# A change to a kernel

A Trainium2 kernel in Tile for eight cores. Each change is traced through the code before it is run; then its result is given, and at the end why.

## The inputs

From the reference program:

~~~python
D_MODEL = 1024
BATCH = 1
SEQ = 1024
DEPTH = 1
MIX_WIDTH = D_MODEL
POOL_CH = D_MODEL // 4
POOL_GROUPS = 4
POOL_GROUP_DIM = POOL_CH // POOL_GROUPS
POOL_WINDOWS = (2, 4, 8, 16)
CONV_CH = D_MODEL // 4
DW_CONV_LEN = 31
MEM_TOKENS = 256
MEM_HEADS = 4
MEM_CH = D_MODEL // 2
MEM_HEAD_DIM = MEM_CH // MEM_HEADS
IN_PROJ_WIDTH = POOL_CH + 2 * CONV_CH + MEM_CH
N_EXPERTS = 64
TOP_K = 8
EXPERT_DIM = D_MODEL // 4
SHARED_DIM = D_MODEL // 4
ROUTED_SCALE = 2.5
MOE_BLOCK = 128
LN_EPS = 1e-5
DEEPNORM_ALPHA = float((2 * DEPTH) ** 0.25)
DEEPNORM_BETA = float((8 * DEPTH) ** -0.25)
kernel_name = "hymba_pool_conformer_memattn_moe_deepnorm"
_drawn_inputs = setup_float32
def setup_float32(seed: int = 0) -> dict:
    key = jax.random.key(0)
    ks = jax.random.split(key, 26)
    f32 = jnp.float32
    nrm = lambda k, shape, scale: jax.random.normal(k, shape, f32) * scale
    L = DEPTH
    return {
        "x": nrm(ks[0], (BATCH, SEQ, D_MODEL), 1.0),
        "mem": nrm(ks[1], (BATCH, MEM_TOKENS, D_MODEL), 1.0),
        "w_in": nrm(ks[2], (L, D_MODEL, IN_PROJ_WIDTH), D_MODEL ** -0.5),
        "w_pool": nrm(ks[3], (L, POOL_GROUPS, POOL_GROUP_DIM, POOL_GROUP_DIM), POOL_GROUP_DIM ** -0.5),
        "pool_scale": 1.0 + nrm(ks[4], (L, POOL_CH), 0.02),
        "w_dw": nrm(ks[5], (L, DW_CONV_LEN, CONV_CH), DW_CONV_LEN ** -0.5),
        "b_dw": nrm(ks[6], (L, CONV_CH), 0.02),
        "conv_norm_g": 1.0 + nrm(ks[7], (L, CONV_CH), 0.02),
        "conv_norm_b": nrm(ks[8], (L, CONV_CH), 0.02),
        "w_kv": nrm(ks[9], (L, D_MODEL, 2 * MEM_CH), D_MODEL ** -0.5),
        "w_out": nrm(ks[10], (L, MIX_WIDTH, D_MODEL), MIX_WIDTH ** -0.5 * DEEPNORM_BETA),
        "ln1_g": 1.0 + nrm(ks[11], (L, D_MODEL), 0.02),
        "ln1_b": nrm(ks[12], (L, D_MODEL), 0.02),
        "w_router": nrm(ks[13], (L, D_MODEL, N_EXPERTS), D_MODEL ** -0.5),
        "router_bias": nrm(ks[14], (L, N_EXPERTS), 0.01),
        "w_gate": nrm(ks[15], (L, N_EXPERTS, D_MODEL, EXPERT_DIM), D_MODEL ** -0.5),
        "w_up": nrm(ks[16], (L, N_EXPERTS, D_MODEL, EXPERT_DIM), D_MODEL ** -0.5),
        "w_down": nrm(ks[17], (L, N_EXPERTS, EXPERT_DIM, D_MODEL), EXPERT_DIM ** -0.5 * DEEPNORM_BETA),
        "w_gate_sh": nrm(ks[18], (L, D_MODEL, SHARED_DIM), D_MODEL ** -0.5),
        "w_up_sh": nrm(ks[19], (L, D_MODEL, SHARED_DIM), D_MODEL ** -0.5),
        "w_down_sh": nrm(ks[20], (L, SHARED_DIM, D_MODEL), SHARED_DIM ** -0.5 * DEEPNORM_BETA),
        "ln2_g": 1.0 + nrm(ks[21], (L, D_MODEL), 0.02),
        "ln2_b": nrm(ks[22], (L, D_MODEL), 0.02),
        "mem_norm_g": 1.0 + nrm(ks[23], (D_MODEL,), 0.02),
        "mem_norm_b": nrm(ks[24], (D_MODEL,), 0.02),
    }
def setup_float32(seed=0):
    import zlib
    import numpy as np
    out = dict(_drawn_inputs(seed))
    spreads = {}
    factors = {'pool_scale': 10.256,
     'b_dw': 3.132,
     'conv_norm_g': 12.042,
     'conv_norm_b': 11.91,
     'ln2_g': 20.662,
     'ln2_b': 21.341,
     'mem_norm_g': 8.0,
     'mem_norm_b': 10.68}
    for name, (base, spread) in spreads.items():
        noise = np.random.default_rng([zlib.crc32(name.encode()), seed]).standard_normal(out[name].shape)
        drawn = base * np.exp(spread * noise) if base else spread * noise
        out[name] = __import__('jax').numpy.asarray(drawn.astype(out[name].dtype))
    for name, factor in factors.items():
        out[name] = (out[name] * factor).astype(out[name].dtype)
    return out
def setup_inputs():
    return {k: jnp.asarray(v).astype(jnp.bfloat16) for k, v in setup_float32(0).items()}
~~~

## The kernel

This version passes the check below. Parts that the changes do not touch are left out, as marked.

~~~python
import numpy as np
import ml_dtypes
import concourse.bass as bass
from concourse import mybir
F32 = mybir.dt.float32
F16 = mybir.dt.float16
BF = mybir.dt.bfloat16
U32 = mybir.dt.uint32
I32 = mybir.dt.int32
ALU = mybir.AluOpType
ACTF = mybir.ActivationFunctionType
AX = mybir.AxisListType
ALL8 = ("core_a", "core_b", "hbm")
# ... lines 14 to 31 stand in the diff
        t0 = 128 * c
        for g, w in enumerate((2, 4, 8, 16)):
            lo = w // 2
            hi = w - 1 - lo
            for t in range(128):
                a, b = max(t0 + t - lo, 0), min(t0 + t + hi + 1, 1024)
                for s in range(a, b):
# ... lines 39 to 42 left out
                    elif r < 0:
                        p16[c, r + 16, 512 + g * 128 + t] = v
                    else:
                        p16[c, r - 128 + 16, 512 + g * 128 + t] = v
        for j in range(8):
            p16[c, 8 * c + j, 1024 + j] = 1.0
        p32[c, 0:16, 0] = 0.0 if c == 0 else 1.0
# ... lines 50 to 55 stand in the diff
    return c16, p16, p32, cbf
def kernel(tc, ins, outs):
    nc = tc.nc
    x, mem = ins["x"], ins["mem"]
    out = outs[0]
    V, S, G, T, SP = nc.vector, nc.scalar, nc.gpsimd, nc.tensor, nc.sync
# ... lines 62 to 66 left out
    pid = SP.partition_id()
    from contextlib import ExitStack
    with ExitStack() as es:
        dram = es.enter_context(tc.tile_pool(name="dram", bufs=1, space=bass.MemoryType.DRAM))
        cp = es.enter_context(tc.sbuf_pool(name="cp", bufs=1))
        wp = es.enter_context(tc.sbuf_pool(name="wp", bufs=1))
        pt = es.enter_context(tc.psum_pool(name="pt", bufs=2))
        pm = es.enter_context(tc.psum_pool(name="pm", bufs=3))
        pa = es.enter_context(tc.psum_pool(name="pa", bufs=3))
        def PT(shape, dt=F16):
            return pt.tile(shape, dt, name="t", tag="t")
        def PM(shape, dt=F32):
            return pm.tile(shape, dt, name="m", tag="m")
# ... lines 80 to 102 stand in the diff
        V.memset(pw[:], -0.5)
# ... lines 104 to 115 stand in the diff
            cng = ap.tile([128, 256], BF, name="cng")
            cnb = ap.tile([128, 256], BF, name="cnb")
            wpl = ap.tile([128, 2, 128], BF, name="wpl")
            ln1g = ap.tile([128, 1024], BF, name="ln1g")
            ln1b = ap.tile([128, 1024], BF, name="ln1b")
            wr = ap.tile([128, 8, 64], BF, name="wr")
            rb = ap.tile([128, 64], BF, name="rb")
            V.memset(vecs[:], 0.0)
            V.memset(wpl[:], 0.0)
            SP.dma_start(out=cbf[:], in_=cbfd[:, :])
            SP.dma_start(out=mem_sb[:], in_=mem[0].rearrange("(t p) d -> p t d", p=128))
            SP.dma_start(out=vecs[0:8, :], in_=ins["mem_norm_g"][:].rearrange("(k p) -> k p", p=128))
            SP.dma_start(out=vecs[8:16, :], in_=ins["mem_norm_b"][:].rearrange("(k p) -> k p", p=128))
            SP.dma_start(out=vecs[16:18, :], in_=ins["pool_scale"][0].rearrange("(k p) -> k p", p=128))
            SP.dma_start(out=wkv[:], in_=ins["w_kv"][0].rearrange("(k p) c -> p k c", p=128))
            SP.dma_start(out=wdw[:], in_=ins["w_dw"][0])
            SP.dma_start(out=x_sb[:], in_=x[0, bass.ds(pid * 128, 128), :])
            SP.dma_start(out=xh[0:16, :], in_=x[0, bass.ds((pid * 128 + 1008) % 1024, 16), :])
            SP.dma_start(out=xh[16:32, :], in_=x[0, bass.ds((pid * 128 + 128) % 1024, 16), :])
            SP.dma_start(out=p32[:], in_=p32d[bass.ds(pid, 1), :, :].rearrange("o p f -> p (o f)"))
            SP.dma_start(out=c16[:], in_=c16d[:, :])
            win_v = ins["w_in"][0].rearrange("(k p) c -> p k c", p=128)
            SP.dma_start(out=win[:, :, 256:768], in_=win_v[:, :, 256:768])
            SP.dma_start(out=win[:, :, 0:256], in_=win_v[:, :, 0:256])
            SP.dma_start(out=win[:, :, 768:1280], in_=win_v[:, :, 768:1280])
            SP.dma_start(out=p16[:], in_=p16d[bass.ds(pid, 1), :, :].rearrange("o p f -> p (o f)"))
            SP.dma_start(out=bdw[:], in_=ins["b_dw"][0:1, :])
            for g in range(4):
                r0 = 64 * (g % 2)
                SP.dma_start(out=wpl[r0:r0 + 64, g // 2, r0:r0 + 64], in_=ins["w_pool"][0, g])
            SP.dma_start(out=cng[:], in_=ins["conv_norm_g"][0:1, :].to_broadcast([128, 256]))
            SP.dma_start(out=cnb[:], in_=ins["conv_norm_b"][0:1, :].to_broadcast([128, 256]))
            SP.dma_start(out=wout[:], in_=ins["w_out"][0].rearrange("(k p) c -> p k c", p=128))
            SP.dma_start(out=ln1g[:], in_=ins["ln1_g"][0:1, :].to_broadcast([128, 1024]))
            SP.dma_start(out=ln1b[:], in_=ins["ln1_b"][0:1, :].to_broadcast([128, 1024]))
            SP.dma_start(out=wr[:], in_=ins["w_router"][0].rearrange("(k p) c -> p k c", p=128))
            SP.dma_start(out=rb[:], in_=ins["router_bias"][0:1, :].to_broadcast([128, 64]))
# ... lines 153 to 160 stand in the diff
            def load_expert(ev, wgt, wdt):
# ... lines 162 to 177 stand in the diff
                    for t in range(2):
                        T.transpose(ps[:, k, 128 * t:128 * t + 128],
# ... lines 180 to 188 stand in the diff
            st = PM([128, 512])
            for k in range(8):
                T.matmul(st[:, 0:256], onesbf, memT[:, k, :], start=(k == 0), stop=(k == 7))
            for k in range(8):
                T.matmul(st[:, 256:512], onesbf, sq[:, k, :], start=(k == 0), stop=(k == 7))
            cb = PM([128, 2])
            for k in range(8):
                T.matmul(cb[:, 0:1], gwh[:, k, :], onesbf[:, 0:1], start=(k == 0), stop=False)
            for k in range(8):
                T.matmul(cb[:, 0:1], gwl[:, k, :], onesbf[:, 0:1], start=False, stop=(k == 7))
            for k in range(8):
                T.matmul(cb[:, 1:2], wkv[:, k, :], vT[:, 8 + k:9 + k], start=(k == 0), stop=(k == 7))
            kvp = PM([128, 256])
            for k in range(8):
# ... lines 203 to 230 stand in the diff
            ps = PT([128, 8, 128], BF)
            for k in range(8):
                T.transpose(ps[:, k, :], x_sb[:, k * 128:(k + 1) * 128], ibf)
            V.tensor_copy(xT[:, :, 16:144], ps[:])
            ps = PT([128, 8, 32], BF)
            for k in range(8):
                T.transpose(ps[:, k, :], xh[:, k * 128:(k + 1) * 128], ibf[0:32, 0:32])
            V.tensor_copy(xT[:, :, 0:16], ps[:, :, 0:16])
            V.tensor_copy(xT[:, :, 144:160], ps[:, :, 16:32])
            S.copy(xhT[:], ps[:])
            wps = PT([128, 2, 32], BF)
            for ct in range(2):
# ... lines 243 to 249 stand in the diff
            glu = ap.tile([128, 2, 160], F16, name="glu")
            for ct in range(2):
                va = PM([128, 160])
                vg = PM([128, 160])
                for k in range(8):
                    T.matmul(vg[:], win[:, k, 512 + ct * 128:640 + ct * 128], xT[:, k, :], start=(k == 0), stop=(k == 7))
                for k in range(8):
                    T.matmul(va[:], win[:, k, 256 + ct * 128:384 + ct * 128], xT[:, k, :], start=(k == 0), stop=(k == 7))
                th = ap.tile([128, 160], F32, name="th", tag="th", bufs=2)
                S.activation(th[:], vg[:], ACTF.Tanh, scale=0.5)
                V.scalar_tensor_tensor(glu[:, ct, :], th[:], 1.0, va[:], ALU.add, ALU.mult)
            cv = PA([128, 256])
            for ct in range(2):
                o = cv[:, ct * 128:(ct + 1) * 128]
                T.matmul(o, onesbf[0:1, :], bdw[:, ct * 128:(ct + 1) * 128], start=True, stop=False)
                for k in range(31):
                    T.matmul(o, glu[:, ct, k + 1:k + 129], diag[:, ct, k, :], start=False, stop=(k == 30))
            mxT = ap.tile([128, 8, 128], F16, name="mxT")
            def ln_stats(src_list, name):
                st6 = ap.tile([128, len(src_list), 6], F32, name="st6" + name)
                mv = ap.tile([128, 4], F32, name="mv" + name)
                for i, s_ in enumerate(src_list):
                    V.bn_stats(st6[:, i, :], s_)
                V.bn_aggr(mv[:, 0:2], st6[:].rearrange("p a b -> p (a b)"))
                V.tensor_scalar(mv[:, 2:3], mv[:, 1:2], EPS, None, ALU.add)
# ... lines 275 to 284 stand in the diff
            ps = PT([128, 2, 128])
            for ct in range(2):
                T.transpose(ps[:, ct, :], yc[:, ct * 128:(ct + 1) * 128], ident)
            V.tensor_scalar(mxT[:, 2:4, :], ps[:], 0.5, None, ALU.mult)
            uo = ap.tile([128, 256], F16, name="uo")
            uh = ap.tile([32, 256], F16, name="uh")
            up = PM([128, 256])
            for k in range(8):
                T.matmul(up[:], xT[:, k, 16:144], win[:, k, 0:256], start=(k == 0), stop=(k == 7))
            S.copy(uo[:], up[:])
            up2 = PM([32, 256])
            for k in range(8):
                T.matmul(up2[:], xhT[:, k, :], win[:, k, 0:256], start=(k == 0), stop=(k == 7))
            S.copy(uh[:], up2[:])
            dps = PM([128, 4, 128])
# ... lines 300 to 303 left out
            dT = ap.tile([128, 2, 128], F16, name="dT")
            for g in range(4):
                r0 = 64 * (g % 2)
                S.copy(dT[r0:r0 + 64, g // 2, :], dps[r0:r0 + 64, g, :])
            yp = PM([128, 2, 128])
            for c in range(2):
                T.matmul(yp[:, c, :], wpl[:, c, :], dT[:, c, :], start=True, stop=True)
            for c in range(2):
                V.tensor_scalar(mxT[:, c, :], yp[:, c, :], vT[:, 16 + c:17 + c], None, ALU.mult)
            qps = PM([128, 4, 128])
            for h in range(4):
                for k in range(8):
                    T.matmul(qps[:, h, :], win[:, k, 768 + h * 128:896 + h * 128], xT[:, k, 16:144], start=(k == 0), stop=(k == 7))
            qh = ap.tile([128, 4, 128], F16, name="qh")
# ... lines 318 to 324 stand in the diff
                    T.transpose(ps[:, 2 * h + t, :], kvg[:, 4 + h, 128 * t:128 * t + 128], ident)
            V.tensor_copy(vsb[:], ps[:].rearrange("p (h t) d -> p h t d", h=4))
            sc_ = 128.0 ** -0.5
# ... lines 328 to 336 stand in the diff
                    h = 2 * hp + hh
                    o = sp_[:, hh, :]
                    T.matmul(o, qh[:, h, :], kvg[:, h, 0:256], start=True, stop=False)
                    T.matmul(o, qh[:, h, :], kvg[:, h, 256:512], start=False, stop=False)
                    T.matmul(o, ql[:, h, :], kvg[:, h, 0:256], start=False, stop=True)
                V.tensor_reduce(nm[:, 2 * hp:2 * hp + 2], sp_[:], AX.X, ALU.max)
                V.tensor_scalar(nm[:, 2 * hp:2 * hp + 2], nm[:, 2 * hp:2 * hp + 2], -sc_, None, ALU.mult)
                for hh in range(2):
                    h = 2 * hp + hh
                    S.activation(pe[:, h, :], sp_[:, hh, :], ACTF.Exp, bias=nm[:, h:h + 1], scale=sc_, accum_out=den[:, h:h + 1])
                V.reciprocal(rden[:, 2 * hp:2 * hp + 2], den[:, 2 * hp:2 * hp + 2])
                for hh in range(2):
                    h = 2 * hp + hh
                    V.tensor_scalar(pn[:, h, :], pe[:, h, :], rden[:, h:h + 1], None, ALU.mult)
                ps = PT([128, 4, 128])
                for hh in range(2):
                    for t in range(2):
                        T.transpose(ps[:, 2 * hh + t, :], pn[:, 2 * hp + hh, 128 * t:128 * t + 128], ident)
                V.tensor_copy(pTs[:, 2 * hp:2 * hp + 2], ps[:].rearrange("p (h t) d -> p h t d", h=2))
            ops = PM([128, 4, 128])
            for h in range(4):
# ... lines 358 to 364 stand in the diff
                    T.matmul(mp[:], mxT[:, c, :], wout[:, c, n * 512:(n + 1) * 512], start=(c == 0), stop=(c == 7))
                V.scalar_tensor_tensor(r1[:, n * 512:(n + 1) * 512], x_sb[:, n * 512:(n + 1) * 512], ALPHA, mp[:], ALU.mult, ALU.add)
# ... lines 367 to 419 stand in the diff
            P1 = bp.tile([64, 1024], F16, name="P1")
# ... lines 421 to 519 stand in the diff
                inc = cc.remote_dma_broadcast_einops(rec[:], part[0:1024, :], remote_sem=cc.sems[0], rearrange="R (S p) f -> S p R f")
                cc.wait_inc(cc.sems[0], inc, acquire=[rec[:]])
            r2 = fp.tile([128, 1024], F32, name="r2")
            for n in range(2):
                f = PA([128, 512])
# ... lines 525 to 528 left out
                V.scalar_tensor_tensor(r2[:, n * 512:(n + 1) * 512], x1[:, n * 512:(n + 1) * 512], ALPHA, f[:], ALU.mult, ALU.add)
# ... lines 530 to 534 left out
            V.tensor_scalar(mv[:, 2:3], mv[:, 1:2], EPS, None, ALU.add)
            rstd_of(mv[:, 3:4], mv[:, 2:3], 1)
# ... lines 537 to 540 left out
            with tc.collective(replica_groups=GROUPS, shared_outs=[oall[:]], sems=1) as cc:
                inc = cc.remote_dma_broadcast_einops(oall[:], ob[:], remote_sem=cc.sems[0], repeat="R p f -> S p R f")
                cc.wait_inc(cc.sems[0], inc, acquire=[oall[:]])
            SP.dma_start(out=out[0].rearrange("(r p) f -> p r f", p=128), in_=oall[:])
~~~

## The check

Each version is built for the chip and then run in the instruction-level simulator with its race detector on. The run must end, and the outputs must be finite and agree with the reference within bounds. A version can fail by a data race, a semaphore race, a deadlock, NaN or inf, wrong values, a read of memory that it has not written, or a refusal by the build. The simulator fills memory that was never written with NaN and refuses most reads of bytes that still belong to an earlier tile. Tile gives a tile its slot at its first write; tiles of one tag take their slots in the order in which the code first writes them, while other ready work may be reordered; a deadlock over slots is found when the kernel is built.

## Change 1, to the kernel above

~~~diff
--- before.py
+++ after.py
@@ -14,18 +14,22 @@
 GROUPS = [list(range(8))]
 ALPHA = float(2 ** 0.25)
 EPS = 1e-5
-NPOS = 16
+CAP = 192
+HC = 96
+NX = 6
+NP = 8 + NX
 def input_shard_spec():
     return {"w_kv": (None, None, ALL8)}
 def _consts():
-    c16 = np.zeros((128, 512), np.float16)
+    c16 = np.zeros((128, 544), np.float16)
     c16[:, 0:128] = np.eye(128)
-    c16[:, 128:256] = np.arange(128)[None, :] + 1
-    c16[:, 256:384] = 128.0
-    c16[0:64, 384:448] = np.triu(np.ones((64, 64)), 1)
-    c16[0:64, 448] = np.arange(64)
-    c16[:, 456:464] = np.arange(8)[None, :] * 128 + np.arange(128)[:, None] + 1
-    c16[:, 464:465] = 1.0
+    c16[:, 128:320] = np.arange(CAP)[None, :] + 1
+    c16[:, 320:448] = CAP
+    c16[0:64, 448:512] = np.triu(np.ones((64, 64)), 1)
+    c16[0:64, 512] = np.arange(64)
+    c16[:, 513] = 1.0
+    c16[:, 520:528] = np.arange(8)[None, :] * 128 + np.arange(128)[:, None] + 1
+    c16[:, 528:533] = (np.arange(5)[None, :] + 1) * CAP
     p16 = np.zeros((8, 128, 1032), np.float16)
     p32 = np.zeros((8, 128, 16), np.float32)
     for c in range(8):
@@ -50,6 +54,7 @@
         p32[c, 16:32, 0] = 0.0 if c == 7 else 1.0
         p32[c, :, 1:9] = 8 * np.arange(8)[None, :] + c
         p32[c, :, 9] = 1024 + np.arange(128) + 1
+        p32[c, :, 10] = 1024 + HC + np.arange(128) + 1
     cbf = np.zeros((128, 256), ml_dtypes.bfloat16)
     cbf[:, 0:128] = np.eye(128)
     cbf[:, 128:256] = 1.0
@@ -80,23 +85,23 @@
         def PA(shape, dt=F32):
             return pa.tile(shape, dt, name="a", tag="a")
         xall = dram.tile([1024, 1024], F16, name="xall")
-        part = dram.tile([1152, 1024], BF, name="part")
-        c16 = cp.tile([128, 512], F16, name="c16")
+        part = dram.tile([1216, 1024], BF, name="part")
+        c16 = cp.tile([128, 544], F16, name="c16")
         cbf = cp.tile([128, 256], BF, name="cbf")
         p16 = cp.tile([128, 1032], F16, name="p16")
         p32 = cp.tile([128, 16], F32, name="p32")
         x1 = cp.tile([128, 1024], F16, name="x1")
         zero = cp.tile([128, 1024], BF, name="zero")
-        pw = cp.tile([128, 256], F32, name="pw")
-        wg_e = wp.tile([128, 4, 8, 512], BF, name="wg_e")
-        wd_e = wp.tile([128, 4, 2, 1024], BF, name="wd_e")
+        pw = cp.tile([128, 4], F32, name="pw")
+        wg_e = wp.tile([128, 6, 8, 512], BF, name="wg_e")
+        wd_e = wp.tile([128, 6, 2, 1024], BF, name="wd_e")
         wg_s = wp.tile([128, 8, 512], BF, name="wg_s")
         wd_s = wp.tile([128, 2, 1024], BF, name="wd_s")
         hTs = cp.tile([128, 2, 128], F16, name="hTs")
         ln2g = cp.tile([128, 1024], BF, name="ln2g")
         ln2b = cp.tile([128, 1024], BF, name="ln2b")
         ident = c16[:, 0:128]
-        iota1 = c16[:, 128:256]
+        iota1 = c16[:, 128:320]
         ibf = cbf[:, 0:128]
         onesbf = cbf[:, 128:256]
         V.memset(zero[:], 0.0)
@@ -104,12 +109,18 @@
         def rstd_of(dst, var_ap, n):
             G.tensor_tensor(dst, var_ap, pw[:, 0:n], ALU.pow)
         with tc.sbuf_pool(name="ap", bufs=1) as ap:
-            mem_sb = ap.tile([128, 2, 1024], BF, name="mem_sb")
-            wkv = ap.tile([128, 8, 128], BF, name="wkv")
+            win = ap.tile([128, 8, 1280], BF, name="win")
+            diag = ap.tile([128, 2, 31, 128], BF, name="diag")
             vecs = ap.tile([32, 128], BF, name="vecs")
+            vT = ap.tile([128, 32], BF, name="vT")
+            kvg = ap.tile([128, 8, 512], F16, name="kvg")
+            kvs = ap.tile([128, 512], F16, name="kvs")
+            mstk = ExitStack()
+            m1 = mstk.enter_context(tc.sbuf_pool(name="m1", bufs=1))
+            mem_sb = m1.tile([128, 2, 1024], BF, name="mem_sb")
+            wkv = m1.tile([128, 8, 128], BF, name="wkv")
             x_sb = ap.tile([128, 1024], BF, name="x_sb")
             xh = ap.tile([32, 1024], BF, name="xh")
-            win = ap.tile([128, 8, 1280], BF, name="win")
             wout = ap.tile([128, 8, 1024], BF, name="wout")
             wdw = ap.tile([31, 256], BF, name="wdw")
             bdw = ap.tile([1, 256], BF, name="bdw")
@@ -153,8 +164,6 @@
             SP.dma_start(out=wg_s[:, :, 0:256], in_=ins["w_gate_sh"][0].rearrange("(k p) c -> p k c", p=128))
             SP.dma_start(out=wg_s[:, :, 256:512], in_=ins["w_up_sh"][0].rearrange("(k p) c -> p k c", p=128))
             SP.dma_start(out=wd_s[:], in_=ins["w_down_sh"][0].rearrange("(k p) c -> p k c", p=128))
-            for i in range(9):
-                SP.dma_start(out=part[128 * i:128 * (i + 1), :], in_=zero[:])
             wgd = ins["w_gate"][0].rearrange("e (k p) c -> p e k c", p=128)
             wud = ins["w_up"][0].rearrange("e (k p) c -> p e k c", p=128)
             wdd = ins["w_down"][0].rearrange("e (k p) c -> p e k c", p=128)
@@ -162,16 +171,20 @@
                 SP.dma_start(out=wgt[:, :, 0:256], in_=wgd[:, bass.ds(ev, 1), :, :].rearrange("p o k c -> p (o k) c"))
                 SP.dma_start(out=wgt[:, :, 256:512], in_=wud[:, bass.ds(ev, 1), :, :].rearrange("p o k c -> p (o k) c"))
                 SP.dma_start(out=wdt, in_=wdd[:, bass.ds(ev, 1), :, :].rearrange("p o k c -> p (o k) c"))
-            for e in range(4):
+            for e in range(6):
                 load_expert(pid * 8 + e, wg_e[:, e], wd_e[:, e])
+                if e == 0:
+                    for i in range(4):
+                        SP.dma_start(out=part[256 * i:256 * (i + 1), :].rearrange("(a p) f -> p a f", p=128), in_=zero[:].unsqueeze(1).to_broadcast([128, 2, 1024]))
+                    SP.dma_start(out=part[1024:1152, :], in_=zero[:])
+                    SP.dma_start(out=part[1152:1216, :], in_=zero[0:64, :])
             SP.dma_start(out=ln2g[:], in_=ins["ln2_g"][0:1, :].to_broadcast([128, 1024]))
             SP.dma_start(out=ln2b[:], in_=ins["ln2_b"][0:1, :].to_broadcast([128, 1024]))
             vps = PT([128, 32], BF)
             T.transpose(vps[:], vecs[:], ibf[0:32, 0:32])
-            vT = ap.tile([128, 32], BF, name="vT")
             V.tensor_copy(vT[:], vps[:])
-            memT = ap.tile([128, 8, 256], BF, name="memT")
-            sq = ap.tile([128, 8, 256], F16, name="sq")
+            memT = m1.tile([128, 8, 256], BF, name="memT")
+            sq = m1.tile([128, 8, 256], F16, name="sq")
             for q in range(2):
                 ps = PT([128, 4, 256], BF)
                 for k in range(4):
@@ -180,9 +193,9 @@
                                     mem_sb[:, t, (4 * q + k) * 128:(4 * q + k + 1) * 128], ibf)
                 V.tensor_copy(memT[:, 4 * q:4 * q + 4, :], ps[:])
                 S.activation(sq[:, 4 * q:4 * q + 4, :], ps[:], ACTF.Square, scale=1.0 / 16.0)
-            prod = ap.tile([128, 8, 128], F32, name="prod")
-            gwh = ap.tile([128, 8, 128], F16, name="gwh")
-            gwl = ap.tile([128, 8, 128], F16, name="gwl")
+            prod = m1.tile([128, 8, 128], F32, name="prod")
+            gwh = m1.tile([128, 8, 128], F16, name="gwh")
+            gwl = m1.tile([128, 8, 128], F16, name="gwl")
             V.tensor_tensor(prod[:], wkv[:], vT[:, 0:8].unsqueeze(2).to_broadcast([128, 8, 128]), ALU.mult)
             V.tensor_copy(gwh[:], prod[:])
             V.tensor_tensor(gwl[:], prod[:], gwh[:], ALU.subtract)
@@ -203,28 +216,30 @@
                 T.matmul(kvp[:], gwh[:, k, :], memT[:, k, :], start=(k == 0), stop=False)
             for k in range(8):
                 T.matmul(kvp[:], gwl[:, k, :], memT[:, k, :], start=False, stop=(k == 7))
-            mu = ap.tile([128, 256], F32, name="mu")
-            msq = ap.tile([128, 256], F32, name="msq")
-            var = ap.tile([128, 256], F32, name="var")
-            rsm = ap.tile([128, 256], F32, name="rsm")
+            mu = m1.tile([128, 256], F32, name="mu")
+            msq = m1.tile([128, 256], F32, name="msq")
+            var = m1.tile([128, 256], F32, name="var")
+            rsm = var
             cbs = ap.tile([128, 2], F32, name="cbs")
             V.tensor_scalar(mu[:], st[:, 0:256], 1.0 / 1024, None, ALU.mult)
             V.tensor_tensor(msq[:], mu[:], mu[:], ALU.mult)
             V.scalar_tensor_tensor(var[:], st[:, 256:512], 0.25, msq[:], ALU.mult, ALU.subtract)
             V.tensor_scalar(var[:], var[:], 0.0, EPS, ALU.max, ALU.add)
-            rstd_of(rsm[:], var[:], 256)
+            S.activation(var[:], var[:], ACTF.Sqrt)
+            V.reciprocal(rsm[:], var[:])
             V.tensor_scalar(cbs[:, 0:1], cb[:, 0:1], -1.0, None, ALU.mult)
             V.tensor_copy(cbs[:, 1:2], cb[:, 1:2])
-            t1 = ap.tile([128, 256], F32, name="t1")
-            kvs = ap.tile([128, 512], F16, name="kvs")
+            t1 = msq
             V.scalar_tensor_tensor(t1[:], mu[:], cbs[:, 0:1], kvp[:], ALU.mult, ALU.add)
             V.tensor_tensor(t1[:], t1[:], rsm[:], ALU.mult)
             V.tensor_scalar(kvs[:, 0:256], t1[:], cbs[:, 1:2], None, ALU.add)
             V.scalar_tensor_tensor(kvs[:, 256:512], t1[:], cbs[:, 1:2], kvs[:, 0:256], ALU.add, ALU.subtract)
-            kvg = ap.tile([128, 8, 512], F16, name="kvg")
             with tc.collective(replica_groups=GROUPS, shared_outs=[kvg[:]], sems=1) as cc:
                 inc = cc.remote_dma_broadcast_einops(kvg[:], kvs[:], remote_sem=cc.sems[0], repeat="R p f -> S p R f")
                 cc.wait_inc(cc.sems[0], inc, acquire=[kvg[:]])
+            mstk.close()
+            astk = ExitStack()
+            a2 = astk.enter_context(tc.sbuf_pool(name="a2", bufs=1, reuse_waits="tile"))
             xT = ap.tile([128, 8, 160], BF, name="xT")
             xhT = ap.tile([128, 8, 32], BF, name="xhT")
             V.tensor_scalar(xh[:], xh[:], p32[0:32, 0:1], None, ALU.mult)
@@ -243,7 +258,6 @@
                 T.transpose(wps[:, ct, 0:31], wdw[:, ct * 128:(ct + 1) * 128], ibf[0:31, 0:31])
             wdT = ap.tile([128, 2, 32], F32, name="wdT")
             V.tensor_scalar(wdT[:, :, 0:31], wps[:, :, 0:31], 0.5, None, ALU.mult)
-            diag = ap.tile([128, 2, 31, 128], BF, name="diag")
             for ct in range(2):
                 for k in range(31):
                     V.tensor_scalar(diag[:, ct, k, :], ibf, wdT[:, ct, k:k + 1], None, ALU.mult)
@@ -275,10 +289,10 @@
                 rstd_of(mv[:, 3:4], mv[:, 2:3], 1)
                 return mv
             mv = ln_stats([cv[:]], "c")
-            yl = ap.tile([128, 256], F32, name="yl")
+            yl = a2.tile([128, 256], F32, name="yl")
             V.scalar_tensor_tensor(yl[:], cv[:], mv[:, 0:1], cng[:], ALU.subtract, ALU.mult)
             V.scalar_tensor_tensor(yl[:], yl[:], mv[:, 3:4], cnb[:], ALU.mult, ALU.add)
-            yth = ap.tile([128, 256], F32, name="yth")
+            yth = a2.tile([128, 256], F32, name="yth")
             S.activation(yth[:], yl[:], ACTF.Tanh, scale=0.5)
             yc = ap.tile([128, 256], F16, name="yc")
             V.scalar_tensor_tensor(yc[:], yth[:], 1.0, yl[:], ALU.add, ALU.mult)
@@ -318,7 +332,7 @@
             ql = ap.tile([128, 4, 128], F16, name="ql")
             S.copy(qh[:], qps[:])
             V.tensor_tensor(ql[:], qps[:], qh[:], ALU.subtract)
-            vsb = ap.tile([128, 4, 2, 128], F16, name="vsb")
+            vsb = a2.tile([128, 4, 2, 128], F16, name="vsb")
             ps = PT([128, 8, 128])
             for h in range(4):
                 for t in range(2):
@@ -328,9 +342,9 @@
             nm = ap.tile([128, 4], F32, name="nm")
             den = ap.tile([128, 4], F32, name="den")
             rden = ap.tile([128, 4], F32, name="rden")
-            pe = ap.tile([128, 4, 256], F32, name="pe")
-            pn = ap.tile([128, 4, 256], F16, name="pn")
-            pTs = ap.tile([128, 4, 2, 128], F16, name="pTs")
+            pe = a2.tile([128, 4, 256], F32, name="pe")
+            pn = a2.tile([128, 4, 256], F16, name="pn")
+            pTs = a2.tile([128, 4, 2, 128], F16, name="pTs")
             for hp in range(2):
                 sp_ = PM([128, 2, 256])
                 for hh in range(2):
@@ -358,7 +372,7 @@
                 for t in range(2):
                     T.matmul(ops[:, h, :], vsb[:, h, t, :], pTs[:, h, t, :], start=(t == 0), stop=(t == 1))
             S.copy(mxT[:, 4:8, :], ops[:])
-            r1 = ap.tile([128, 1024], F32, name="r1")
+            r1 = a2.tile([128, 1024], F32, name="r1")
             for n in range(2):
                 mp = PA([128, 512])
                 for c in range(8):
@@ -367,53 +381,56 @@
             mv = ln_stats([r1[:, 0:512], r1[:, 512:1024]], "1")
             V.scalar_tensor_tensor(r1[:], r1[:], mv[:, 0:1], ln1g[:], ALU.subtract, ALU.mult)
             V.scalar_tensor_tensor(x1[:], r1[:], mv[:, 3:4], ln1b[:], ALU.mult, ALU.add)
-            with tc.collective(replica_groups=GROUPS, shared_outs=[xall[:]], sems=1) as cc:
-                inc = cc.remote_dma_broadcast_einops(xall[:], x1[:], remote_sem=cc.sems[0], repeat="R p f -> S (R p) f")
-                cc.wait_inc(cc.sems[0], inc, acquire=[xall[:]])
-            x1T = ap.tile([128, 8, 128], F16, name="x1T")
-            ps = PT([128, 8, 128])
-            for k in range(8):
-                T.transpose(ps[:, k, :], x1[:, k * 128:(k + 1) * 128], ident)
-            S.copy(x1T[:], ps[:])
-            lg = PM([128, 64])
-            for k in range(8):
-                T.matmul(lg[:], x1T[:, k, :], wr[:, k, :], start=(k == 0), stop=(k == 7))
-            rt = ap.tile([128, 6, 64], F32, name="rt")
-            rs_ = ap.tile([128, 12], F32, name="rs_")
-            gt = ap.tile([128, 64], F16, name="gt")
-            S.activation(rt[:, 0, :], lg[:], ACTF.Tanh, scale=0.5)
-            V.tensor_scalar(rt[:, 1, :], rt[:, 0, :], 0.5, 0.5, ALU.mult, ALU.add)
-            V.tensor_tensor(rt[:, 2, :], rt[:, 1, :], rb[:], ALU.add)
-            V.max(rs_[:, 0:8], rt[:, 2, :])
-            V.match_replace(rt[:, 3, :], rs_[:, 0:8], rt[:, 2, :], -1e30)
-            V.tensor_tensor(rt[:, 4, :], rt[:, 2, :], rt[:, 3, :], ALU.not_equal)
-            V.scalar_tensor_tensor(rt[:, 5, :], rt[:, 1, :], 1.0, rt[:, 4, :], ALU.mult, ALU.mult, accum_out=rs_[:, 8:9])
-            V.reciprocal(rs_[:, 9:10], rs_[:, 8:9])
-            V.tensor_scalar(gt[:], rt[:, 5, :], rs_[:, 9:10], 2.5, ALU.mult, ALU.mult)
-            ps = PT([64, 128])
-            T.transpose(ps[:], gt[:], ident)
-            gTs = ap.tile([64, 128], F16, name="gTs")
-            V.tensor_copy(gTs[:], ps[:])
             gTa = cp.tile([64, 8, 128], F16, name="gTa")
-            with tc.collective(replica_groups=GROUPS, shared_outs=[gTa[:]], sems=1) as cc:
-                inc = cc.remote_dma_broadcast_einops(gTa[:], gTs[:], remote_sem=cc.sems[0], repeat="R e t -> S e R t")
-                cc.wait_inc(cc.sems[0], inc, acquire=[gTa[:]])
+            with tc.collective(replica_groups=GROUPS, shared_outs=[xall[:], gTa[:]], sems=2) as cc:
+                inc1 = cc.remote_dma_broadcast_einops(xall[:], x1[:], remote_sem=cc.sems[0], repeat="R p f -> S (R p) f")
+                x1T = a2.tile([128, 8, 128], F16, name="x1T")
+                ps = PT([128, 8, 128])
+                for k in range(8):
+                    T.transpose(ps[:, k, :], x1[:, k * 128:(k + 1) * 128], ident)
+                S.copy(x1T[:], ps[:])
+                lg = PM([128, 64])
+                for k in range(8):
+                    T.matmul(lg[:], x1T[:, k, :], wr[:, k, :], start=(k == 0), stop=(k == 7))
+                rt = a2.tile([128, 6, 64], F32, name="rt")
+                rs_ = a2.tile([128, 12], F32, name="rs_")
+                gt = a2.tile([128, 64], F16, name="gt")
+                S.activation(rt[:, 0, :], lg[:], ACTF.Tanh, scale=0.5)
+                V.tensor_scalar(rt[:, 1, :], rt[:, 0, :], 0.5, 0.5, ALU.mult, ALU.add)
+                V.tensor_tensor(rt[:, 2, :], rt[:, 1, :], rb[:], ALU.add)
+                V.max(rs_[:, 0:8], rt[:, 2, :])
+                V.match_replace(rt[:, 3, :], rs_[:, 0:8], rt[:, 2, :], -1e30)
+                V.tensor_tensor(rt[:, 4, :], rt[:, 2, :], rt[:, 3, :], ALU.not_equal)
+                V.scalar_tensor_tensor(rt[:, 5, :], rt[:, 1, :], 1.0, rt[:, 4, :], ALU.mult, ALU.mult, accum_out=rs_[:, 8:9])
+                V.reciprocal(rs_[:, 9:10], rs_[:, 8:9])
+                V.tensor_scalar(gt[:], rt[:, 5, :], rs_[:, 9:10], 2.5, ALU.mult, ALU.mult)
+                ps = PT([64, 128])
+                T.transpose(ps[:], gt[:], ident)
+                gTs = a2.tile([64, 128], F16, name="gTs")
+                V.tensor_copy(gTs[:], ps[:])
+                inc2 = cc.remote_dma_broadcast_einops(gTa[:], gTs[:], remote_sem=cc.sems[1], repeat="R e t -> S e R t")
+                cc.wait_inc(cc.sems[1], inc2, acquire=[gTa[:]])
+                cc.wait_inc(cc.sems[0], inc1, acquire=[xall[:]])
             gu = PM([128, 512])
             for k in range(8):
                 T.matmul(gu[:], x1T[:, k, :], wg_s[:, k, :], start=(k == 0), stop=(k == 7))
-            sg = ap.tile([128, 256], F32, name="sg")
-            hs = ap.tile([128, 256], F16, name="hs")
+            sg = a2.tile([128, 256], F32, name="sg")
+            hs = a2.tile([128, 256], F16, name="hs")
             S.activation(sg[:], gu[:, 0:256], ACTF.Silu)
             V.tensor_tensor(hs[:], sg[:], gu[:, 256:512], ALU.mult)
             ps = PT([128, 2, 128])
             for t in range(2):
                 T.transpose(ps[:, t, :], hs[:, t * 128:(t + 1) * 128], ident)
             V.tensor_copy(hTs[:], ps[:])
-        with tc.sbuf_pool(name="bp", bufs=1, reuse_waits="tile") as bp, tc.sbuf_pool(name="b2", bufs=2, reuse_waits="tile") as b2, tc.sbuf_pool(name="b3", bufs=3, reuse_waits="tile") as b3:
-            wg_f = bp.tile([128, 4, 8, 512], BF, name="wg_f")
-            wd_f = bp.tile([128, 4, 2, 1024], BF, name="wd_f")
-            for e in range(4):
-                load_expert(pid * 8 + 4 + e, wg_f[:, e], wd_f[:, e])
+            astk.close()
+        with ExitStack() as bs:
+            bp = bs.enter_context(tc.sbuf_pool(name="bp", bufs=1, reuse_waits="tile"))
+            b2 = bs.enter_context(tc.sbuf_pool(name="b2", bufs=2, reuse_waits="tile"))
+            b4 = bs.enter_context(tc.sbuf_pool(name="b4", bufs=4, reuse_waits="tile"))
+            wg_f = bp.tile([128, 2, 8, 512], BF, name="wg_f")
+            wd_f = bp.tile([128, 2, 2, 1024], BF, name="wd_f")
+            for e in range(2):
+                load_expert(pid * 8 + 6 + e, wg_f[:, e], wd_f[:, e])
             gflat = gTa[:].rearrange("e r t -> e (r t)")
             mask = bp.tile([64, 1024], F16, name="mask")
             incl = bp.tile([64, 1024], F16, name="incl")
@@ -421,99 +438,148 @@
             V.tensor_scalar(mask[:], gflat, 0.0, None, ALU.is_gt)
             V.tensor_tensor_scan(incl[:], mask[:], mask[:], 0.0, ALU.add, ALU.max)
             V.tensor_tensor(P1[:], incl[:], mask[:], ALU.mult)
-            cnt = bp.tile([64, 4], F32, name="cnt")
-            ci = bp.tile([64, 2], I32, name="ci")
-            xe = bp.tile([64, 1], F16, name="xe")
-            V.tensor_scalar(cnt[:, 0:1], incl[:, 1023:1024], -1.0, 0.0, ALU.add, ALU.max)
-            V.tensor_copy(ci[:, 0:1], cnt[:, 0:1])
-            V.tensor_single_scalar(ci[:, 1:2], ci[:, 0:1], 7, ALU.logical_shift_right)
-            V.tensor_copy(xe[:], ci[:, 1:2])
-            V.tensor_copy(cnt[:, 1:2], ci[:, 1:2])
-            stp = PM([64, 1])
-            T.matmul(stp[:], c16[0:64, 384:448], xe[:], start=True, stop=True)
-            V.tensor_copy(cnt[:, 2:3], stp[:])
-            dj = bp.tile([64, 8], F32, name="dj")
-            aj = bp.tile([64, 8], F32, name="aj")
-            sel = bp.tile([64, 16], F16, name="sel")
-            b1 = bp.tile([64, 8], F16, name="b1")
+            sel = bp.tile([64, NP], F16, name="sel")
             V.tensor_copy(sel[:, 0:8], p16[0:64, 1024:1032])
-            V.tensor_scalar(dj[:], p32[0:64, 1:9], cnt[:, 2:3], None, ALU.subtract)
-            V.tensor_scalar(aj[:], dj[:], 0.0, None, ALU.is_ge)
-            V.scalar_tensor_tensor(sel[:, 8:16], dj[:], cnt[:, 1:2], aj[:], ALU.is_lt, ALU.mult)
-            V.scalar_tensor_tensor(b1[:], dj[:], 1.0, sel[:, 8:16], ALU.add, ALU.mult)
-            bjp = PM([128, 16])
-            T.matmul(bjp[:, 0:8], c16[0:64, 256:384], b1[:], start=True, stop=True)
-            T.matmul(bjp[0:1, 8:16], c16[0:64, 448:449], sel[:, 8:16], start=True, stop=True)
-            ejs = bp.tile([1, 8], I32, name="ejs")
-            bjs = bp.tile([128, 8], F32, name="bjs")
-            V.tensor_copy(ejs[:], bjp[0:1, 8:16])
-            V.tensor_copy(bjs[:], bjp[:, 0:8])
-            psl = PM([128, 8, 32])
-            for tt in range(8):
-                T.matmul(psl[:, tt, 0:16], P1[:, tt * 128:(tt + 1) * 128], sel[:], start=True, stop=True)
-                T.matmul(psl[:, tt, 16:32], gTa[:, tt, :], sel[:], start=True, stop=True)
-            Psel = bp.tile([128, 8, 16], F32, name="Psel")
-            TG = bp.tile([128, 8, 16, 2], F16, name="TG")
-            V.tensor_copy(Psel[:, :, 0:8], psl[:, :, 0:8])
-            V.tensor_tensor(Psel[:, :, 8:16], psl[:, :, 8:16], bjs[:].unsqueeze(1).to_broadcast([128, 8, 8]), ALU.subtract)
-            V.tensor_copy(TG[:, :, :, 0], c16[:, 456:464].unsqueeze(2).to_broadcast([128, 8, 16]))
-            V.tensor_copy(TG[:, :, :, 1], psl[:, :, 16:32])
-            def expert_block(i):
-                if i < 4:
-                    wg, wd = wg_e[:, i], wd_e[:, i]
-                elif i < 8:
-                    wg, wd = wg_f[:, i - 4], wd_f[:, i - 4]
-                else:
-                    wgt = b2.tile([128, 8, 512], BF, name="wgx")
-                    wdt = b2.tile([128, 2, 1024], BF, name="wdx")
-                    load_expert(SP.value_load(ejs[0:1, i - 8:i - 7], min_val=0, max_val=63), wgt, wdt[:])
-                    wg, wd = wgt[:], wdt[:]
-                R = b2.tile([128, 8, 128], F16, name="R")
+            Psel = bp.tile([128, 8, NP], F32, name="Psel")
+            TG = bp.tile([128, 8, NP, 2], F16, name="TG")
+            V.tensor_copy(TG[:, :, :, 0], c16[:, 520:528].unsqueeze(2).to_broadcast([128, 8, NP]))
+            def tables(lo, hi):
+                n = hi - lo
+                psl = PM([128, 8, 2, n])
+                for tt in range(8):
+                    T.matmul(psl[:, tt, 0, :], P1[:, tt * 128:(tt + 1) * 128], sel[:, lo:hi], start=True, stop=True)
+                    T.matmul(psl[:, tt, 1, :], gTa[:, tt, :], sel[:, lo:hi], start=True, stop=True)
+                return psl
+            psl = tables(0, 8)
+            V.tensor_copy(Psel[:, :, 0:8], psl[:, :, 0, :])
+            V.tensor_copy(TG[:, :, 0:8, 1], psl[:, :, 1, :])
+            def index(i):
+                R = b2.tile([128, 8, CAP], F16, name="R")
                 for tt in range(8):
                     V.tensor_scalar(R[:, tt, :], iota1, Psel[:, tt, i:i + 1], None, ALU.is_equal)
-                tb = PM([128, 2])
-                for tt in range(8):
-                    T.matmul(tb[:], R[:, tt, :], TG[:, tt, i, :], start=(tt == 0), stop=(tt == 7))
-                gi = b3.tile([128, 1], U32, name="gi")
-                si = b3.tile([128, 1], U32, name="si")
-                zf = b3.tile([128, 2], F32, name="zf")
-                V.tensor_scalar(gi[:], tb[:, 0:1], -1.0, 0.0, ALU.add, ALU.max)
-                V.tensor_scalar(zf[:, 0:1], tb[:, 0:1], 0.0, p32[:, 9:10], ALU.is_equal, ALU.mult)
-                V.scalar_tensor_tensor(si[:], tb[:, 0:1], -1.0, zf[:, 0:1], ALU.add, ALU.add)
-                V.tensor_copy(zf[:, 1:2], tb[:, 1:2])
-                xg = b3.tile([128, 1024], F16, name="xg")
-                G.indirect_dma_start(out=xg[:], out_offset=None, in_=xall[:, :],
-                                     in_offset=bass.IndirectOffsetOnAxis(ap=gi[:, 0:1], axis=0))
-                ps = PT([128, 8, 128])
-                for k in range(8):
-                    T.transpose(ps[:, k, :], xg[:, k * 128:(k + 1) * 128], ident)
-                xgT = b2.tile([128, 8, 128], F16, name="xgT")
-                S.copy(xgT[:], ps[:])
-                gu = PM([128, 512])
-                for k in range(8):
-                    T.matmul(gu[:], xgT[:, k, :], wg[:, k, :], start=(k == 0), stop=(k == 7))
-                sg = b2.tile([128, 256], F32, name="sg")
-                h = b2.tile([128, 256], F16, name="h")
-                S.activation(sg[:], gu[:, 0:256], ACTF.Silu)
-                V.scalar_tensor_tensor(h[:], sg[:], zf[:, 1:2], gu[:, 256:512], ALU.mult, ALU.mult)
-                ps2 = PT([128, 2, 128])
-                for t in range(2):
-                    T.transpose(ps2[:, t, :], h[:, t * 128:(t + 1) * 128], ident)
-                hT = b2.tile([128, 2, 128], F16, name="hT")
-                V.tensor_copy(hT[:], ps2[:])
-                y = b3.tile([128, 1024], BF, name="y")
-                for n in range(2):
-                    yp = PA([128, 512])
-                    for t in range(2):
-                        T.matmul(yp[:], hT[:, t, :], wd[:, t, n * 512:(n + 1) * 512], start=(t == 0), stop=(t == 1))
-                    if n == 0:
-                        V.tensor_copy(y[:, 0:512], yp[:])
-                    else:
-                        S.copy(y[:, 512:1024], yp[:])
-                G.indirect_dma_start(out=part[:, :], out_offset=bass.IndirectOffsetOnAxis(ap=si[:, 0:1], axis=0),
-                                     in_=y[:], in_offset=None, compute_op=ALU.add)
-            for i in range(NPOS):
-                expert_block(i)
+                tb = PM([HC, 2, 2])
+                for c in range(2):
+                    for tt in range(8):
+                        T.matmul(tb[:, c, :], R[:, tt, c * HC:(c + 1) * HC], TG[:, tt, i, :], start=(tt == 0), stop=(tt == 7))
+                gi = b4.tile([HC, 2], U32, name="gi")
+                si = b4.tile([HC, 2], U32, name="si")
+                zf = b4.tile([HC, 4], F32, name="zf")
+                V.tensor_scalar(gi[:], tb[:, :, 0], -1.0, 0.0, ALU.add, ALU.max)
+                V.scalar_tensor_tensor(zf[:, 0:2], tb[:, :, 0], 0.0, p32[0:HC, 9:11], ALU.is_equal, ALU.mult)
+                V.scalar_tensor_tensor(si[:], tb[:, :, 0], -1.0, zf[:, 0:2], ALU.add, ALU.add)
+                V.tensor_copy(zf[:, 2:4], tb[:, :, 1])
+                xg = []
+                for c in range(2):
+                    xc = b4.tile([HC, 1024], F16, name="xg%d" % c)
+                    G.indirect_dma_start(out=xc[:], out_offset=None, in_=xall[:, :],
+                                         in_offset=bass.IndirectOffsetOnAxis(ap=gi[:, c:c + 1], axis=0))
+                    xg.append(xc)
+                return xg, si, zf
+            def weights(i):
+                if i < 6:
+                    return wg_e[:, i], wd_e[:, i]
+                if i < 8:
+                    return wg_f[:, i - 6], wd_f[:, i - 6]
+                wgt = b2.tile([128, 8, 512], BF, name="wgx")
+                wdt = b2.tile([128, 2, 1024], BF, name="wdx")
+                load_expert(SP.value_load(ejs[0:1, i - 8:i - 7], min_val=0, max_val=63), wgt, wdt[:])
+                return wgt[:], wdt[:]
+            def xpose(xg):
+                xgT = b2.tile([128, 8, 2, HC], F16, name="xgT")
+                for q in range(2):
+                    ps = PT([128, 4, 2, HC])
+                    for k in range(4):
+                        for c in range(2):
+                            T.transpose(ps[:, k, c, :], xg[c][:, (4 * q + k) * 128:(4 * q + k + 1) * 128], ident[0:HC, 0:HC])
+                    S.copy(xgT[:, 4 * q:4 * q + 4], ps[:])
+                return xgT
+            def hidden(xgT, wg):
+                xf = xgT[:].rearrange("p k c n -> p k (c n)")
+                gp = PM([128, 2, CAP])
+                up = PM([128, 2, CAP])
+                for j in range(2):
+                    for k in range(8):
+                        T.matmul(gp[:, j, :], wg[:, k, j * 128:(j + 1) * 128], xf[:, k, :], start=(k == 0), stop=(k == 7))
+                sg = b2.tile([128, 2, CAP], F32, name="sg")
+                S.activation(sg[:], gp[:], ACTF.Silu)
+                for j in range(2):
+                    for k in range(8):
+                        T.matmul(up[:, j, :], wg[:, k, 256 + j * 128:384 + j * 128], xf[:, k, :], start=(k == 0), stop=(k == 7))
+                hT = b2.tile([128, 2, CAP], BF, name="hT")
+                V.tensor_tensor(hT[:], sg[:], up[:], ALU.mult)
+                return hT
+            prev = []
+            def down(hT, wd, zf, si):
+                cur = []
+                for c in range(2):
+                    y = b4.tile([HC, 1024], BF, name="y%d" % c)
+                    for n in range(2):
+                        yp = PA([HC, 512])
+                        for t in range(2):
+                            T.matmul(yp[:], hT[:, t, c * HC:(c + 1) * HC], wd[:, t, n * 512:(n + 1) * 512], start=(t == 0), stop=(t == 1))
+                        if n == 0:
+                            V.tensor_scalar(y[:, 0:512], yp[:], zf[:, 2 + c:3 + c], None, ALU.mult)
+                        else:
+                            S.activation(y[:, 512:1024], yp[:], ACTF.Copy, scale=zf[:, 2 + c:3 + c])
+                    G.indirect_dma_start(out=part[:, :], out_offset=bass.IndirectOffsetOnAxis(ap=si[:, c:c + 1], axis=0),
+                                         in_=y[:], in_offset=None, compute_op=ALU.add)
+            def extras():
+                cnt = bp.tile([64, 4], F32, name="cnt")
+                kk = bp.tile([64, 8], F32, name="kk")
+                xe = bp.tile([64, 1], F16, name="xe")
+                V.tensor_copy(cnt[:, 0:1], incl[:, 1023:1024])
+                V.tensor_scalar(kk[:, 0:5], c16[0:64, 528:533], cnt[:, 0:1], 0.0, ALU.is_lt, ALU.add, accum_out=cnt[:, 1:2])
+                V.tensor_copy(xe[:], cnt[:, 1:2])
+                stp = PM([64, 1])
+                T.matmul(stp[:], c16[0:64, 448:512], xe[:], start=True, stop=True)
+                V.tensor_copy(cnt[:, 2:3], stp[:])
+                dj = bp.tile([64, NX], F32, name="dj")
+                aj = bp.tile([64, NX], F32, name="aj")
+                b1 = bp.tile([64, NX], F16, name="b1")
+                V.tensor_scalar(dj[:], p32[0:64, 1:1 + NX], cnt[:, 2:3], None, ALU.subtract)
+                V.tensor_scalar(aj[:], dj[:], 0.0, None, ALU.is_ge)
+                V.scalar_tensor_tensor(sel[:, 8:NP], dj[:], cnt[:, 1:2], aj[:], ALU.is_lt, ALU.mult)
+                V.scalar_tensor_tensor(b1[:], dj[:], 1.0, sel[:, 8:NP], ALU.add, ALU.mult)
+                bjp = PM([128, 16])
+                T.matmul(bjp[:, 0:NX], c16[0:64, 320:448], b1[:], start=True, stop=True)
+                T.matmul(bjp[0:1, 8:8 + NX], c16[0:64, 512:513], sel[:, 8:NP], start=True, stop=True)
+                T.matmul(bjp[0:1, 14:15], c16[0:64, 513:514], xe[:], start=True, stop=True)
+                ejs = bp.tile([1, 8], I32, name="ejs")
+                bjs = bp.tile([128, NX], F32, name="bjs")
+                V.tensor_copy(ejs[:, 0:7], bjp[0:1, 8:15])
+                V.tensor_copy(bjs[:], bjp[:, 0:NX])
+                psl = tables(8, NP)
+                V.tensor_tensor(Psel[:, :, 8:NP], psl[:, :, 0, :], bjs[:].unsqueeze(1).to_broadcast([128, 8, NX]), ALU.subtract)
+                V.tensor_copy(TG[:, :, 8:NP, 1], psl[:, :, 1, :])
+                return ejs
+            ET = mybir.EngineType
+            with tc.manual_schedule(engines={ET.PE, ET.Pool, ET.DVE, ET.Activation}):
+                NF = 9
+                tabs = [index(0), index(1)]
+                ejs = extras()
+                tabs.append(index(2))
+                xT_ = xpose(tabs[0][0])
+                wdp = hp = None
+                for i in range(NF):
+                    wg, wd = weights(i)
+                    nx = xpose(tabs[i + 1][0]) if i + 1 < NF else None
+                    h = hidden(xT_, wg)
+                    if i + 3 < NF:
+                        tabs.append(index(i + 3))
+                    if i:
+                        down(hp, wdp, tabs[i - 1][2], tabs[i - 1][1])
+                    xT_, hp, wdp = nx, h, wd
+                down(hp, wdp, tabs[NF - 1][2], tabs[NF - 1][1])
+            nxr = nc.values_load(ejs[0:1, 6:7], min_val=0, max_val=48)
+            def more(j):
+                if j >= NX:
+                    return
+                with tc.If(nxr > 8 * j):
+                    xg, si, zf = index(8 + j)
+                    wg, wd = weights(8 + j)
+                    down(hidden(xpose(xg), wg), wd, zf, si)
+                    more(j + 1)
+            more(1)
         with tc.sbuf_pool(name="fp", bufs=1) as fp:
             rec = fp.tile([128, 8, 1024], BF, name="rec")
             with tc.collective(replica_groups=GROUPS, shared_outs=[rec[:]], sems=1) as cc:
~~~

### Trace

1. Hunks in diff order.
   - Constants: `CAP = 192`, `HC = 96`, `NX = 6`, `NP = 14`; `c16` has 544 columns; `p32` column 10 is added.
   - Tiles: `part` 1216 rows, `pw` 4 columns, `wg_e`/`wd_e` six experts, `iota1` 192 wide.
   - `ap` is reordered; pools `m1` and `a2` share a region in turn; `rsm = var`, `t1 = msq`; Sqrt plus reciprocal replace the pow.
   - Zeroing of `part` moves after the first expert load and uses a broadcast source.
   - The two collectives `xall` and `gTa` become one with two semaphores, routing work inside.
   - Expert phase: pools `bp`, `b2`, `b4` (4 slots); functions `index`, `xpose`, `hidden`, `down`, `extras`; `tc.manual_schedule` over PE, Pool, DVE and Activation; nested `tc.If` for further extras.

2. Does SBUF hold the first phase? `wp`: 49152 + 24576 + 8192 + 4096 = 86016. `cp` padded to 32 bytes: 1088+512+2080+64+2048+2048+32+512+2048+2048+2048 = 14528. `ap`: 45888 up to `kvs`; 74176 after `rb`; then cbs 32, xT 2560, xhT 512, wdT 256, glu 640, th 1280, mxT 2048, conv statistics 64, yc 512, uo and uh 1024, dT 512, qh and ql 2048, three softmax columns 96, LN statistics 96, giving 85856. `m1`: 4096+2048+4096+4096+4096+2048+2048+3072 = 25600. Total 212000. The Trainium skill's SBUF page gives 224 KiB less 16 KiB of descriptor scratch, which leaves about 212,800, so about 800 bytes remain. `a2` needs 21952, less than `m1`.

3. Does SBUF hold the expert phase? `bp` 31904, `b2` 41472 (R 6144, wgx 16384, wdx 8192, xgT 6144, sg 3072, hT 1536), `b4` 33152. With 100544 below them the total is 207072. It fits with about 5,800 bytes to spare.

4. Are constants and readers consistent? `c16[0:64, 448:512]` is the triangle, 512 the expert numbers, 513 ones, 520:528 token numbers up to 1024 (exact in fp16), 528:533 multiples 192 to 960. `extras` reads these same columns. A count of 1024 gives five extras; the sum of extras is at most 8192/192, hence 42, below the 48 places of `NX * 8`. That closes capacity.

5. Do empty places stay in bounds? For a zero `tb`, `si` is -1 + 1024 + p + 1 = 1024+p for chunk 0 (to 1119), and 1120+p for chunk 1 (to 1215). `part` has 1216 rows, all zeroed by the four broadcasts, the 128-row and the 64-row copy. Rows are distinct within each scatter.

6. PSUM groups. `tb[HC, 2, 2]` runs chunk 0 for eight matmuls to `stop`, then chunk 1 with `start`. Clearing bits of the bank touches no data of the finished chunk, as the Trainium skill's PSUM page states. `gp` and `up` are separate tiles of 1536 bytes, with their two `j` groups likewise one after the other. The transposes in `xpose` write runs of 96 two-byte elements from 4-byte-aligned starts. No loss here.

7. In-place aliases. `S.activation(var[:], var[:], ACTF.Sqrt)` then `V.reciprocal(rsm[:], var[:])` use identical patterns with `var >= EPS`. `t1 = msq` is written after the last reader of `msq`, the variance line. `rstd_of` now has only callers with n = 1 in the printed lines, inside the 4 columns of `pw`.

8. Slots of the expert pipeline. `index` takes one `gi`, `si`, `zf`, `xg0`, `xg1` each from `b4`, four slots per tag. Before the loop: `index(0)`, `index(1)`, `index(2)` hold slots 0, 1, 2. Trip i = 0: `xpose(tabs[1][0])`, `hidden`, then `index(3)` takes slot 3; `if i:` is false, so no `down` has been written yet. Four `zf` and four `si` tiles are live.

9. Trip i = 1. The code order is `xpose(tabs[2][0])`, `hidden(xT_, wg)`, then `tabs.append(index(4))`, and only then `down(hp, wdp, tabs[0][2], tabs[0][1])`. Does `index(4)` find a slot? For `xg` yes: slot 0 held xg of position 0, whose last reader is `xpose(tabs[0][0])` before the loop. For `gi` yes: its reader is gather 0. For `zf` the fifth tile needs the slot of `zf` 0. Its readers include `V.tensor_scalar(y[:, 0:512], yp[:], zf[:, 2 + c:3 + c], ...)` and the Activation copy in `down` of position 0, both written later in the same trip. `si` 0 likewise awaits the scatter in that `down`.

10. Can the later `down` run first and free the slot? The block is under `tc.manual_schedule(engines={ET.PE, ET.Pool, ET.DVE, ET.Activation})`, which by its name and engine list keeps those engines in written order. On DVE, `V.scalar_tensor_tensor(zf[:, 0:2], ...)` of `index(4)` stands before the `V.tensor_scalar` of `down(0)`. The first needs the release of `zf` 0; the release needs the second. No other slot of the tag is nearer to release: `zf` 1 is read by `down(1)`, later still. DVE is strict FIFO by the Trainium skill, so nothing on the chip would reorder it either. The wait is circular.

11. Is the offset an artefact of the first trips? In trip 3, `index(6)` would take the slot of position 2, and `down` of position 2 again follows it. In the last trip that indexes, i = 5, `index(8)` wants the slot of position 4, whose `down` follows. Each trip with i from 1 to 5 keeps five positions live against four slots. In an unpinned schedule the ready `down` could be moved ahead; here the pin removes that.

12. Other tags in order. `R` with two slots: `index(2)` follows the matmuls of `index(0)`. `xgT` and `hT`, two slots each: position i+2 comes after the readers of i. `PT` and `PM` tiles are drained by instructions written before the next reuse. `y0`/`y1` have four slots, and each is scattered in the `down` that writes it, so these close.

13. Merged collective: `inc1` and `inc2` use separate semaphores `cc.sems[0]` and `cc.sems[1]`, each with its own wait. `x1` and `gTs` are not rewritten before the waits. How the collective context admits compute inside it is not printed; nothing shown makes two increments meet one wait.

14. Weighing. Space, indices and PSUM groups hold, the tightest being about 800 bytes in the first phase. The certain fault is the fifth `zf` and `si` request in trip 1, ahead of the `down` that would release the first, in a pinned order. It does not depend on data or timing and should be found while slots are assigned at the build. The remaining doubt is whether the pinned scheduling really forbids moving `down` ahead. The forecast is a deadlock over slots.

Verdict before the run: it deadlocks (chance of passing: 13 in 100).

### Result

The version deadlocked.

~~~text
concourse.bass_interp.DeadlockException: Deadlock detected!
Tile zf_1215 (needed by I-1217, InstTensorScalarPtr from kernel.py::468) is waiting for a slot of tag 'zf' (without tag= or offset=, a tile's tag is its name) of pool 'b4' (bufs=4); all of that tag's slots are held by zf_1115, zf_869, zf_910, zf_994.
If the tiles on a line above must be live at the same time, raise bufs= for their tag or give some of them another tag.
Core 0, ins I-1218, InstTensorScalarPtr from kernel.py::469 deadlocked waiting for instruction I-1217, InstTensorScalarPtr from kernel.py::468 to complete in instruction I-1218
Core 0, ins I-1219, InstTensorCopy from kernel.py::470 deadlocked waiting for instruction I-1218, InstTensorScalarPtr from kernel.py::469 to start in instruction I-1219
Core 0, ins I-1232, InstTensorScalarPtr from kernel.py::521 deadlocked waiting for instruction I-1219, InstTensorCopy from kernel.py::470 to start in instruction I-1232
Core 0, ins I-1239, InstDMACopy from kernel.py::524 deadlocked waiting for instruction I-1232, InstTensorScalarPtr from kernel.py::521 to complete in instruction I-1239
Core 0, ins I-1244, InstTensorScalarPtr from kernel.py::521 deadlocked waiting for instruction I-1232, InstTensorScalarPtr from kernel.py::521 to start in instruction I-1244
Core 0, ins I-1250, InstRegisterMove from kernel.py::524 deadlocked waiting for instruction I-1239, InstDMACopy from kernel.py::524 to start in instruction I-1250
Core 0, ins I-1251, InstDMACopy from kernel.py::524 deadlocked waiting for instruction I-1244, InstTensorScalarPtr from kernel.py::521 to complete in instruction I-1251
Core 0, ins I-1251, InstDMACopy from kernel.py::524 deadlocked waiting for instruction I-1239, InstDMACopy from kernel.py::524 to complete in instruction I-1251
Core 0, ins I-1310, InstTensorTensor from kernels/tile_own_
~~~

## Trying a fix

Step 9 found it: zf_1215 is the request of `index(4)`, and the four holders are positions 0 to 3. Pinned I-1217 precedes I-1232 of `down`. Tag `si` has the same five live tiles, so both tags need five slots, which keeps the written order.

~~~diff
--- before.py
+++ after.py
@@ -463,6 +463,6 @@
                         T.matmul(tb[:, c, :], R[:, tt, c * HC:(c + 1) * HC], TG[:, tt, i, :], start=(tt == 0), stop=(tt == 7))
                 gi = b4.tile([HC, 2], U32, name="gi")
-                si = b4.tile([HC, 2], U32, name="si")
-                zf = b4.tile([HC, 4], F32, name="zf")
+                si = b4.tile([HC, 2], U32, name="si", tag="si", bufs=5)
+                zf = b4.tile([HC, 4], F32, name="zf", tag="zf", bufs=5)
                 V.tensor_scalar(gi[:], tb[:, :, 0], -1.0, 0.0, ALU.add, ALU.max)
                 V.scalar_tensor_tensor(zf[:, 0:2], tb[:, :, 0], 0.0, p32[0:HC, 9:11], ALU.is_equal, ALU.mult)
~~~

`index(4)` gets a fifth slot, and `index(5)` takes that of position 0, whose `down` was written a trip earlier; the rest follow alike. `gi`, `xg0` and `xg1` are read before their reuse, so four suffice. The cost is 64 bytes against about 5,800 spare. The deadlock may have hidden a fault in the merged collective, the nested `tc.If` or the pool reuse, which is the main doubt. Chance of passing: 66 in 100.

The patched version passed the check.

The run confirms that five slots for `zf` and `si` close the circle and that no other fault hidden behind it fails the check, though the patched version was not run on a chip. It does not show that four would be too few for `si` alone, because both tags were raised together. The patch cures the fault, keeps the lookahead and pin, and gives up only 64 bytes; no other printed tag needs mending.

## Why change 1 failed

A slot stays with its tile until the tile's last reader, and a pinned engine cannot take a later release ahead of an earlier request. So where the releases stand behind the request on a pinned engine, or wait for work that does, a tag needs as many slots as it has live tiles in written order. The holding rule is Tile's and the message shows it; the waits in the message show that written order was kept.

Before the change `expert_block(i)` wrote a position's index, scaling and scatter together, with no manual schedule. Each release of `zf` and `si` was therefore written before the next position's request, and three slots of `b3` were enough.

On a chip. The build stops while the instructions are being ordered, so no program exists and nothing reaches a chip.

The trace in hindsight. Steps 8 to 10 decided it, and their count holds. The run settles the open doubt in step 14, whether the pin really keeps `down` behind. Step 11's recount holds: trips 1 to 5 each need a fifth slot. Step 10 rested on a reading of `manual_schedule` by its name, and step 13 on a context whose code is not printed; with `cc.wait_inc` only declaring a gain, the routing work inside is not held, and the patched version passes with the merged collective. Step 3 stands: recounted, `b2` is 6144+16384+8192+6144+3072+1536 = 41472. Step 4 is false in one detail: `extras` does not read `c16[:, 520:528]`; the copy into `TG[:, :, :, 0]`, written before `extras`, reads those columns, and they match, so the step's conclusion is unchanged.

To carry over. When a software pipeline under a manual schedule requests a tile several positions ahead, count the live tiles of each tag from first write to last reader in written order, at the point just before the releasing stage, and compare with `bufs`.
